# A change to a kernel

A Trainium2 kernel in Tile for eight cores. Each change is traced through the code before it is run; then its result is given, and at the end why.

## The inputs

From the reference program:

~~~python
D_MODEL = 2048
BATCH = 1
SEQ = 256
DEPTH = 1
N_MIXERS = 4
GROUP_WIDTH = D_MODEL // N_MIXERS
N_HEADS_GLA = 4
N_HEADS_GDN = 4
N_POOL_GROUPS = 4
N_HEADS_FOX = 4
HEAD_DIM = GROUP_WIDTH // 4
GLA_KEY_DIM = HEAD_DIM // 2
GLA_GATE_RANK = 16
GLA_GATE_TAU = 16.0
GDN_CONV = 4
POOL_WINDOWS = (2, 4, 8, 16)
POOL_GROUP_DIM = GROUP_WIDTH // N_POOL_GROUPS
CHUNK = 64
FOX_BLOCK = 128
D_FF = 256 * int(math.ceil(8 * D_MODEL / 3 / 256))
FFN_CONV = 3
EPS = 1e-6
IN_SPLITS = (
    N_HEADS_GLA * GLA_KEY_DIM,
    N_HEADS_GLA * GLA_KEY_DIM,
    GROUP_WIDTH,
    GROUP_WIDTH,
    GLA_GATE_RANK,
    3 * GROUP_WIDTH,
    GROUP_WIDTH,
    N_HEADS_GDN,
    N_HEADS_GDN,
    GROUP_WIDTH,
    GROUP_WIDTH,
    GROUP_WIDTH,
    GROUP_WIDTH,
    N_HEADS_FOX,
)
IN_WIDTH = sum(IN_SPLITS)
SPLIT_IDX = tuple(sum(IN_SPLITS[:i + 1]) for i in range(len(IN_SPLITS) - 1))
kernel_name = "hybrid_parallel_heads_block"
~~~

## The kernel

This version passes the check below. Parts that the changes do not touch are left out, as marked.

~~~python
from concourse import mybir
import concourse.bass as bass
import numpy as np
import ml_dtypes
F32 = mybir.dt.float32
BF = mybir.dt.bfloat16
ACT = mybir.ActivationFunctionType
ALU = mybir.AluOpType
AX = mybir.AxisListType
EPS = 1e-6
G8 = [list(range(8))]
def input_shard_spec():
    A = ("core_a", "core_b", "hbm")
    return {
        "w_out": (None, None, A),
        "ffn_w_gate": (None, None, A),
        "ffn_w_up": (None, None, A),
        "ffn_w_down": (None, A, None),
        "ffn_conv_w": (None, None, A),
        "ffn_conv_b": (None, A),
    }
def _consts():
# ... lines 23 to 35 left out
    sel = (j[None, :] - 112) == (i[:, None] % 16)
    late = [sel]
    R, p = i // 16, i % 16
    for tt in range(2):
        for half in range(2):
            m = tt * 64 + (R // 2) * 16 + p
            late.append(((R % 2) == half)[:, None] & (m[:, None] == i[None, :]))
    same = ((i[:, None] // 64) == (i[None, :] // 64)) & ((i[:, None] % 16) == (i[None, :] % 16))
    late.append(same)
    late = np.concatenate([m.astype(np.float32) for m in late], 1)
    pool = np.zeros((4, 128, 384), np.float32)
    t = np.arange(256)
    for gi, win in enumerate((2, 4, 8, 16)):
        M = np.zeros((256, 256), np.float32)
        for tt in range(256):
            lo = max(0, tt - win + 1)
            M[tt, lo:tt + 1] = 1.0 / min(tt + 1, win)
            M[tt, tt] -= 1.0
        MT = M.T
        pool[gi, :, 0:256] = MT[0:128, :]
        pool[gi, :, 256:384] = MT[128:256, 128:256]
    b = ml_dtypes.bfloat16
    return early.astype(b), late.astype(b), pool.astype(b)
def kernel(tc, ins, outs):
    nc = tc.nc
    from contextlib import ExitStack
    with ExitStack() as ctx:
        sb = ctx.enter_context(tc.sbuf_pool(name="sb", bufs=1))
        wk = ctx.enter_context(tc.sbuf_pool(name="wk", bufs=2))
        pp = ctx.enter_context(tc.psum_pool(name="pp", bufs=8))
        ctx.enter_context(tc.manual_schedule(engines={mybir.EngineType.SP}))
        _body(tc, nc, ins, outs, sb, wk, pp)
def _body(tc, nc, ins, outs, sb, wk, pp):
    V, S, GP, PE, SY = nc.vector, nc.scalar, nc.gpsimd, nc.tensor, nc.sync
    pid = nc.partition_id()
    cur_pool = [sb]
    def T(shape, dt=BF, name=None, pool=None, tag=None):
        p = pool if pool is not None else cur_pool[0]
        if tag is not None:
            return p.tile(shape, dt, name=name, tag=tag)
        return p.tile(shape, dt, name=name)
    from contextlib import contextmanager
    @contextmanager
    def scope(name):
        with tc.sbuf_pool(name=name, bufs=1) as p:
            old = cur_pool[0]
            cur_pool[0] = p
            try:
                yield p
            finally:
                cur_pool[0] = old
    early_scope = scope("early")
    ep = early_scope.__enter__()
    cur_pool[0] = sb
    def P(shape, dt=F32, name="ps"):
        return pp.tile(shape, dt, tag="ps", name=name)
    def mm(out, l, r, start=True, stop=True):
        return PE.matmul(out, l, r, start=start, stop=stop)
    early, late, poolc = _consts()
    d_early = nc.inline_tensor(early, name="c_early")
    d_late = nc.inline_tensor(late, name="c_late")
    d_pool = nc.inline_tensor(poolc, name="c_pool")
    crow = T([16, 128], name="crow")
    SY.dma_start(out=crow[:], in_=ins["c"][0].rearrange("(k p) -> k p", p=128))
    cst = T([128, 13 * 128], name="cst")
    SY.dma_start(out=cst[:], in_=d_early[:, :])
    (ident, uinc, ustr, lstr, negu, b16u, b16l, c16u, c16l, c32u, c32l, c64u, c64l) = [cst[:, i * 128:(i + 1) * 128] for i in range(13)]
    wmod = ins["w_mod"][0].rearrange("(k p) n -> p k n", p=128)
    wms = {}
    def load_wm(i):
        wms[i] = T([128, 16, 256], name="wm%d" % i, tag="wm%d" % {1: 0, 0: 1, 2: 0, 4: 1, 3: 2, 5: 3}[i])
        return SY.dma_start(out=wms[i][:], in_=wmod[:, :, bass.ds(pid * 256 + i * 2048, 256)])
    vrow = T([30, 128], name="vrow")
    GP.dma_start(out=vrow[0:16, :], in_=ins["norm_mix"][0].rearrange("(k p) -> k p", p=128))
    for i in range(6):
        GP.dma_start(out=vrow[16 + 2 * i:18 + 2 * i, :], in_=ins["b_mod"][0].rearrange("(k p) -> k p", p=128)[bass.ds(pid * 2 + 16 * i, 2), :])
    GP.dma_start(out=vrow[28:30, :], in_=ins["norm_ffn"][0].rearrange("(k p) -> k p", p=128)[bass.ds(pid * 2, 2), :])
    load_wm(1)
    xt = T([128, 2, 2048], name="xt", pool=ep)
    for tt in range(2):
        SY.dma_start(out=xt[:, tt, :], in_=ins["x"][0, tt * 128:(tt + 1) * 128, :])
    load_wm(0)
    identf = T([128, 128], F32, name="identf")
    V.tensor_copy(identf[:], ident)
    uincf = T([128, 128], F32, name="uincf")
    V.tensor_copy(uincf[:], uinc)
    onesb = T([128, 128], name="onesb")
    GP.memset(onesb[:], 1.0)
    onesf = T([128, 128], F32, name="onesf")
    GP.memset(onesf[:], 1.0)
    mhalf = T([128, 8], F32, name="mhalf")
    GP.memset(mhalf[:], -0.5)
    epsT = T([128, 1], F32, name="epsT")
    GP.memset(epsT[:], EPS)
    cth = T([16, 128], F32, name="cth")
    S.activation(cth[:], crow[:], ACT.Tanh, scale=0.5)
    csr = T([16, 128], F32, name="csr")
    V.scalar_tensor_tensor(out=csr[:], in0=cth[:], scalar=1.0, in1=crow[:], op0=ALU.add, op1=ALU.mult)
    csb = T([16, 128], name="csb")
    V.tensor_scalar(out=csb[:], in0=csr[:], scalar1=0.5, scalar2=None, op0=ALU.mult)
    pc = P([128, 16], BF)
    PE.transpose(pc[:], csb[:], ident[0:16, 0:16])
    cs = T([128, 16], name="cs")
    V.tensor_copy(cs[:], pc[:])
    pv = P([128, 30], BF)
    PE.transpose(pv[:], vrow[:], ident[0:30, 0:30])
    vc = T([128, 30], F32, name="vc")
    V.tensor_copy(vc[:], pv[:])
    def gemv_cols(i):
        pm = P([128, 2])
        for dt in range(2):
            for k in range(16):
                mm(pm[:, dt:dt + 1], wms[i][:, k, dt * 128:(dt + 1) * 128], cs[:, k:k + 1], start=(k == 0), stop=(k == 15))
        o = T([128, 2], F32, name="mod%d" % i)
        V.tensor_tensor(out=o[:], in0=pm[:], in1=vc[:, 16 + 2 * i:18 + 2 * i], op=ALU.add)
        return o
    ssx = T([128, 2], F32, name="ssx")
    junk = T([128, 2048], name="junk", pool=ep)
    xn = T([128, 2, 2048], name="xn", pool=ep)
    rx = T([128, 2], F32, name="rx")
    for tt in range(2):
        S.activation(junk[:], xt[:, tt, :], ACT.Square, accum_out=ssx[:, tt:tt + 1])
    V.tensor_scalar(out=rx[:], in0=ssx[:], scalar1=1.0 / 2048, scalar2=EPS, op0=ALU.mult, op1=ALU.add)
    GP.tensor_tensor(out=rx[:], in0=rx[:], in1=mhalf[:, 0:2], op=ALU.pow)
    for tt in range(2):
        V.tensor_scalar(out=xn[:, tt, :], in0=xt[:, tt, :], scalar1=rx[:, tt:tt + 1], scalar2=None, op0=ALU.mult)
    xT = T([128, 16, 256], name="xT", pool=ep)
    for g in range(4):
        px = P([128, 4, 256], BF)
        for kk in range(4):
            for tt in range(2):
                k = g * 4 + kk
                PE.transpose(px[:, kk, tt * 128:(tt + 1) * 128], xn[:, tt, k * 128:(k + 1) * 128], ident)
        if g % 2 == 0:
            V.tensor_copy(xT[:, g * 4:g * 4 + 4, :], px[:])
        else:
            S.copy(xT[:, g * 4:g * 4 + 4, :], px[:])
    m1 = gemv_cols(1)
    m0 = gemv_cols(0)
    msend = T([128, 4], F32, name="msend")
    V.tensor_copy(msend[:, 0:2], m0[:])
    V.tensor_scalar(out=msend[:, 2:4], in0=m1[:], scalar1=1.0, scalar2=None, op0=ALU.add)
    mall = T([128, 8, 4], F32, name="mall")
    def bcast(dst, src, pat, **kw):
        with tc.collective(replica_groups=G8, shared_outs=[dst], sems=1) as cc:
            (sem,) = cc.sems
            inc = cc.remote_dma_broadcast_einops(dst, src, remote_sem=sem, **pat)
            cc.wait_inc(sem, inc, acquire=[dst])
    bcast(mall[:], msend[:], dict(repeat="R p f -> S p R f"))
    A1 = T([128, 8, 2], F32, name="A1")
    V.tensor_tensor(out=A1[:], in0=mall[:, :, 2:4], in1=vc[:, 0:16].rearrange("p (r d) -> p r d", d=2), op=ALU.mult)
    hT = T([128, 16, 256], name="hT", tag="hT")
    for k in range(16):
        V.tensor_scalar(out=hT[:, k, :], in0=xT[:, k, :], scalar1=A1[:, k // 2, k % 2:k % 2 + 1],
                        scalar2=mall[:, k // 2, k % 2:k % 2 + 1], op0=ALU.mult, op1=ALU.add)
    early_scope.__exit__(None, None, None)
    cur_pool[0] = sb
    wi = T([128, 16, 768], name="wi", tag="wi")
    wsm = T([128, 16, 16], name="wsm")
    win = ins["w_in"][0].rearrange("(k p) n -> p k n", p=128)
    ybuf = T([128, 2, 256], name="ybuf")
    def ldw(c0, n, off):
        SY.dma_start(out=wi[:, :, c0:c0 + n], in_=win[:, :, bass.ds(off, n)])
    def projT(c0, n=128):
        p = P([128, 256])
        for k in range(16):
            mm(p[0:n, :], wi[:, k, c0:c0 + n], hT[:, k, :], start=(k == 0), stop=(k == 15))
        return p
    def projN(c0, n, w=None):
        w = wi if w is None else w
        p = P([128, 2, n])
        for tt in range(2):
            for k in range(16):
                mm(p[:, tt, :], hT[:, k, tt * 128:(tt + 1) * 128], w[:, k, c0:c0 + n], start=(k == 0), stop=(k == 15))
        return p
    def rsq(out, in_, n):
        GP.tensor_tensor(out=out, in0=in_, in1=mhalf[:, 0:n], op=ALU.pow)
    def finish(po, gate, n, cols, y0):
        sq = T([128, n, 128], F32, name="fsq%s" % y0)
        S.activation(sq[:], po[:], ACT.Square)
        ss = T([128, n], F32, name="fss%s" % y0)
        V.reduce_sum(out=ss[:], in_=sq[:], axis=AX.X)
        V.tensor_scalar(out=ss[:], in0=ss[:], scalar1=128 * EPS, scalar2=None, op0=ALU.add)
        rr = T([128, n], F32, name="frr%s" % y0)
        rsq(rr[:], ss[:], n)
        yn = T([128, n, 128], name="fyn%s" % y0)
        pt = P([128, n, 128], BF)
        for j in range(n):
            V.scalar_tensor_tensor(out=yn[:, j, :], in0=po[:, j, :], scalar=rr[:, j:j + 1], in1=gate[:, j, :], op0=ALU.mult, op1=ALU.mult)
            PE.transpose(pt[:, j, :], yn[:, j, :], ident)
        return pt
    def gdn_pool(h):
        ldw_small = SY.dma_start(out=wsm[:, :, 0:8], in_=win[:, :, 3600:3608])
        offs = [1552, 2064, 2576, 3088, 3608]
        for j, o in enumerate(offs):
            ldw(j * 128, 128, h * 128 + o)
        cvr = T([13, 128], name="cvr")
        GP.dma_start(out=cvr[0:12, :], in_=ins["gdn_conv"][0].rearrange("j (s c) -> j s c", s=3)[:, :, bass.ds(h * 128, 128)])
        GP.dma_start(out=cvr[12:13, :], in_=ins["pool_scale"][0:1, bass.ds(h * 128, 128)])
        al = T([128, 2], name="al")
        GP.dma_start(out=al[:, 0:1], in_=ins["gdn_a_log"][0:1, bass.ds(h, 1)].broadcast_to([128, 1]))
        GP.dma_start(out=al[:, 1:2], in_=ins["gdn_dt_bias"][0:1, bass.ds(h, 1)].broadcast_to([128, 1]))
        nw = T([128, 128], name="gnw")
        GP.dma_start(out=nw[:], in_=ins["gdn_norm"][0:1, :].broadcast_to([128, 128]))
        wg = T([128, 128], name="pwg")
        GP.dma_start(out=wg[:], in_=ins["pool_w"][0].rearrange("g c d -> (g c) d")[bass.ds(h * 128, 128), :])
        pmt = T([128, 384], name="pmt")
        GP.dma_start(out=pmt[:], in_=d_pool[:, :, :].rearrange("g c d -> (g c) d")[bass.ds(h * 128, 128), :])
        pcv = P([128, 13], BF)
        PE.transpose(pcv[:], cvr[:], ident[0:13, 0:13])
        cv = T([128, 13], F32, name="cv")
        V.tensor_copy(cv[:], pcv[:])
        dg = T([128, 12, 128], name="dg")
        for j in range(12):
            V.tensor_scalar(out=dg[:, j, :], in0=ident, scalar1=cv[:, j:j + 1], scalar2=None, op0=ALU.mult)
        ealog = T([128, 1], F32, name="ealog")
        S.activation(ealog[:], al[:, 0:1], ACT.Exp)
        alf = T([128, 1], F32, name="alf")
        V.tensor_copy(alf[:], al[:, 1:2])
        nw2 = T([128, 128], F32, name="gnw2")
        V.tensor_scalar(out=nw2[:], in0=nw[:], scalar1=0.5 * 128 ** 0.5, scalar2=None, op0=ALU.mult)
        pba = projN(0, 8, wsm)
        ba = T([128, 2, 8], F32, name="ba")
        V.tensor_copy(ba[:], pba[:])
        bs = T([128, 2], F32, name="bs")
        as_ = T([128, 2], F32, name="as_")
        V.tensor_copy(bs[:].unsqueeze(2), ba[:, :, bass.ds(h, 1)])
        V.tensor_copy(as_[:].unsqueeze(2), ba[:, :, bass.ds(h + 4, 1)])
        sp = T([128, 2], F32, name="sp")
        S.activation(sp[:], as_[:], ACT.Softplus, bias=alf[:])
        g = T([128, 2], F32, name="g")
        V.tensor_scalar(out=g[:], in0=sp[:], scalar1=ealog[:, 0:1], scalar2=-1.0, op0=ALU.mult, op1=ALU.mult)
        bt = T([128, 2], F32, name="bt")
        S.activation(bt[:], bs[:], ACT.Tanh, scale=0.5)
        beta = T([128, 2], F32, name="beta")
        V.tensor_scalar(out=beta[:], in0=bt[:], scalar1=0.5, scalar2=0.5, op0=ALU.mult, op1=ALU.add)
        hbeta = T([128, 2], F32, name="hbeta")
        V.tensor_scalar(out=hbeta[:], in0=beta[:], scalar1=0.5, scalar2=None, op0=ALU.mult)
# ... lines 274 to 277 left out
        for tt in range(2):
# ... lines 279 to 282 left out
        GR = T([128, 2, 128], F32, name="GR")
        V.tensor_copy(GR[:], pg[:])
        tmp = T([128, 2, 128], F32, name="gtmp")
        V.tensor_tensor(out=tmp[:], in0=GR[:], in1=identf[:].unsqueeze(1).broadcast_to([128, 2, 128]), op=ALU.mult)
        gc = T([128, 2], F32, name="gc")
        V.reduce_sum(out=gc[:], in_=tmp[:], axis=AX.X)
        D1 = T([128, 2, 128], F32, name="D1")
        D2 = T([128, 2, 128], F32, name="D2")
        for tt in range(2):
# ... lines 292 to 297 left out
        EG = T([128, 128], name="EG")
# ... lines 299 to 304 left out
        V.tensor_tensor(out=bg[:], in0=egc[:], in1=beta[:, 1:2], op=ALU.mult)
        bc2 = lambda m: m.unsqueeze(1).broadcast_to([128, 2, 128])
        G3 = T([128, 2, 128], F32, name="G3")
        GP.tensor_tensor(out=G3[:], in0=E1[:], in1=bc2(uinc), op=ALU.mult)
        G1 = T([128, 2, 128], F32, name="G1")
        V.tensor_tensor(out=G1[:], in0=E1[:], in1=pb[:], op=ALU.mult)
        V.tensor_tensor(out=G1[:], in0=G1[:], in1=bc2(ustr), op=ALU.mult)
        G2 = T([128, 2, 128], F32, name="G2")
        for tt in range(2):
# ... lines 314 to 327 left out
        V.tensor_tensor(out=sq2[:], in0=s2[:, 0:2, :], in1=s2[:, 0:2, :], op=ALU.mult)
# ... lines 329 to 333 left out
        V.tensor_scalar(out=ssb[:], in0=pss[:], scalar1=4 * EPS, scalar2=None, op0=ALU.add)
# ... lines 335 to 342 left out
        V.tensor_tensor(out=qk[:], in0=s2[:, 0:2, :], in1=prow[:].rearrange("p (s a) t -> p s (a t)", s=2), op=ALU.mult)
# ... lines 344 to 347 left out
        V.scalar_tensor_tensor(out=gate[:], in0=gth[:], scalar=1.0, in1=pgt[:], op0=ALU.add, op1=ALU.mult)
        GP.tensor_tensor(out=gate[:], in0=gate[:], in1=bc2(nw2[:]), op=ALU.mult)
# ... lines 350 to 358 left out
        py = P([128, 256])
# ... lines 360 to 362 left out
        for tt in range(2):
# ... lines 364 to 370 left out
        for tt in range(2):
            S.activation(vb[:, tt, :], pn[:, 2 + tt, :], ACT.Copy, scale=hbeta[:, tt:tt + 1])
        qg = T([128, 128], name="qg")
        GP.tensor_tensor(out=qg[:], in0=qk[:, 0, 128:256], in1=EG[:], op=ALU.mult)
        ML = [None, None]
        AT = T([128, 2, 128], name="AT")
        XY = [None, None]
# ... lines 378 to 383 left out
        for tt in range(2):
# ... lines 385 to 418 left out
        for l in range(3):
            nxy = []
            for tt in range(2):
# ... lines 422 to 433 left out
                V.tensor_tensor(out=x2[:, 0:n, :], in0=xy[tt][:, 0:n, :], in1=pr[:, 2:2 + n, :], op=ALU.subtract)
                nxy.append(x2[:])
            xy = nxy
        X = [xy[tt][:, 0, :] for tt in range(2)]
# ... lines 438 to 440 left out
        vn0 = T([128, 128], name="vn0")
        S.copy(vn0[:], pu0[:])
        pw = P([128, 128])
        mm(pw[:], kbg[:], X[1])
        nwT = T([128, 128], name="nwT")
        V.tensor_scalar(out=nwT[:], in0=pw[:], scalar1=-1.0, scalar2=None, op0=ALU.mult)
        pS = P([128, 128])
        mm(pS[:], kS[:], vn0[:])
        S1 = T([128, 128], name="S1")
        S.copy(S1[:], pS[:])
        mm(po[:, 0, :], AT[:, 0, :], vn0[:])
        pu1 = P([128, 128])
        mm(pu1[:], X[1], vb[:, 1, :], stop=False)
        mm(pu1[:], nwT[:], S1[:], start=False)
        vn1 = T([128, 128], name="vn1")
        S.copy(vn1[:], pu1[:])
        mm(po[:, 1, :], qg[:], S1[:], stop=False)
        mm(po[:, 1, :], AT[:, 1, :], vn1[:], start=False)
        pt = finish(po, gate, 2, None, "g")
        S.copy(ybuf[:, 0, :], pt[:].rearrange("p a b -> p (a b)"))
    def gla(i2):
        SY.dma_start(out=wsm[:], in_=win[:, :, 1536:1552])
        ldw(0, 128, i2 * 128)
        ldw(128, 128, i2 * 128 + 256)
        ldw(256, 256, i2 * 256 + 512)
        ldw(512, 256, i2 * 256 + 1024)
        wlr = T([16, 128], name="wlr")
        GP.dma_start(out=wlr[:], in_=ins["gla_w_lr"][0][:, bass.ds(i2 * 128, 128)])
        blr = T([1, 128], name="blr")
        GP.dma_start(out=blr[:], in_=ins["gla_b_lr"][0:1, bass.ds(i2 * 128, 128)])
        nw = T([128, 128], name="lnw")
        GP.dma_start(out=nw[:], in_=ins["gla_norm"][0:1, :].broadcast_to([128, 128]))
        nw2 = T([128, 128], F32, name="lnw2")
        V.tensor_scalar(out=nw2[:], in0=nw[:], scalar1=0.5 * 128 ** 0.5, scalar2=None, op0=ALU.mult)
        pbl = P([128, 1], BF)
        PE.transpose(pbl[:], blr[:], ident[0:1, 0:1])
        nbl = T([128, 1], F32, name="nbl")
        V.tensor_scalar(out=nbl[:], in0=pbl[:], scalar1=-1.0, scalar2=None, op0=ALU.mult)
        plr = P([16, 256])
        for k in range(16):
            mm(plr[:], wsm[:, k, :], hT[:, k, :], start=(k == 0), stop=(k == 15))
        lr = T([16, 256], name="lr")
        S.copy(lr[:], plr[:])
        pz = P([128, 256])
        mm(pz[:], wlr[:], lr[:])
        sp = T([128, 256], F32, name="lsp")
        S.activation(sp[:], pz[:], ACT.Softplus, scale=-1.0, bias=nbl[:])
        ones256 = T([128, 256], F32, name="ones256")
        V.memset(ones256[:], 1.0)
        C = T([128, 256], F32, name="C")
        V.tensor_tensor_scan(out=C[:], data0=ones256[:], data1=sp[:], initial=0.0, op0=ALU.mult, op1=ALU.add)
        Eq = T([128, 384], F32, name="Eq")
        Cb = C[:].rearrange("p (b s) -> p b s", s=32)
        mid = Cb[:, :, 15:16]
        V.tensor_tensor(out=Eq[:, 0:256].rearrange("p (b s) -> p b s", s=32), in0=Cb, in1=mid.broadcast_to([128, 8, 32]), op=ALU.subtract)
        V.tensor_scalar(out=Eq[:, 256:384], in0=C[:, 128:256], scalar1=C[:, 127:128], scalar2=None, op0=ALU.subtract)
        V.tensor_scalar(out=Eq[:, 0:256], in0=Eq[:, 0:256], scalar1=-960.0, scalar2=None, op0=ALU.max)
# ... lines 498 to 501 left out
        V.tensor_scalar(out=Ek[:, 8, :], in0=C[:, 0:128], scalar1=C[:, 127:128], scalar2=None, op0=ALU.subtract)
# ... lines 503 to 513 left out
        V.tensor_tensor(out=qh[:, 0:256], in0=Eqb[:, 0:256], in1=qT[:], op=ALU.mult)
        V.tensor_tensor(out=qh[:, 256:384], in0=Eqb[:, 256:384], in1=qT[:, 128:256], op=ALU.mult)
        kh = T([128, 9, 128], name="kh")
        for tt in range(2):
            V.tensor_tensor(out=kh[:, tt * 4:tt * 4 + 4, :], in0=Ekb[:, tt * 4:tt * 4 + 4, :],
                            in1=kT[:, tt * 128:(tt + 1) * 128].unsqueeze(1).broadcast_to([128, 4, 128]), op=ALU.mult)
        V.tensor_tensor(out=kh[:, 8, :], in0=Ekb[:, 8, :], in1=kT[:, 0:128], op=ALU.mult)
        pvv = projN(256, 256)
        vv = T([128, 2, 256], name="lv")
        S.copy(vv[:], pvv[:])
        pg = projN(512, 256)
        gth = T([128, 2, 256], F32, name="lgth")
        S.activation(gth[:], pg[:], ACT.Tanh, scale=0.5)
        gate = T([128, 4, 128], F32, name="lgate")
        for u in range(2):
            V.scalar_tensor_tensor(out=gate[:, 2 * u:2 * u + 2, :], in0=gth[:, :, u * 128:(u + 1) * 128], scalar=1.0, in1=pg[:, :, u * 128:(u + 1) * 128], op0=ALU.add, op1=ALU.mult)
        GP.tensor_tensor(out=gate[:], in0=gate[:], in1=nw2[:].unsqueeze(1).broadcast_to([128, 4, 128]), op=ALU.mult)
        po = P([128, 4, 128], name="lpo")
        for u in range(2):
# ... lines 533 to 538 left out
            at = T([128, 3, 128], name="lat%d" % u)
            V.tensor_tensor(out=at[:, 0:2, :], in0=pa[:, 0:2, :], in1=uinc.unsqueeze(1).broadcast_to([128, 2, 128]), op=ALU.mult)
            S.copy(at[:, 2, :], pa[:, 2, :])
            vs = slice(u * 128, (u + 1) * 128)
            mm(po[:, 2 * u, :], at[:, 0, :], vv[:, 0, vs])
            mm(po[:, 2 * u + 1, :], at[:, 2, :], vv[:, 0, vs], stop=False)
            mm(po[:, 2 * u + 1, :], at[:, 1, :], vv[:, 1, vs], start=False)
        pt = finish(po, gate, 4, None, "l")
        S.copy(ybuf[:].rearrange("p a b -> p (a b)"), pt[:].rearrange("p a b -> p (a b)"))
    def fox(i2):
        SY.dma_start(out=wsm[:, :, 0:4], in_=win[:, :, 5656:5660])
        ldw(0, 256, i2 * 256 + 4120)
        ldw(256, 256, i2 * 256 + 4632)
        ldw(512, 256, i2 * 256 + 5144)
        fb = T([128, 4], name="fb")
        GP.dma_start(out=fb[:], in_=ins["fox_f_bias"][0:1, :].broadcast_to([128, 4]))
        pf = projN(0, 4, wsm)
        ff = T([128, 2, 4], F32, name="ff")
        V.tensor_tensor(out=ff[:], in0=pf[:], in1=fb[:].unsqueeze(1).broadcast_to([128, 2, 4]), op=ALU.add)
        fs = T([128, 2, 2], F32, name="fs")
        V.tensor_copy(fs[:], ff[:, :, bass.ds(i2 * 2, 2)])
        sp = T([128, 2, 2], F32, name="fsp")
        S.activation(sp[:], fs[:], ACT.Softplus, scale=-1.0)
        spb = T([128, 4, 128], F32, name="spb")
        for u in range(2):
            for tt in range(2):
                V.tensor_scalar(out=spb[:, u * 2 + tt, :], in0=onesf[:], scalar1=sp[:, tt, u:u + 1], scalar2=None, op0=ALU.mult)
        qT, kT = [], []
        for u in range(2):
            p = projT(u * 128)
            q = T([128, 256], name="fq%d" % u)
            S.activation(q[:], p[:], ACT.Copy, scale=128 ** -0.5)
            qT.append(q)
            p = projT(256 + u * 128)
            q = T([128, 256], name="fk%d" % u)
            V.tensor_copy(q[:], p[:])
            kT.append(q)
        pvv = projN(512, 256)
        vv = T([128, 2, 256], name="fv")
        S.copy(vv[:], pvv[:])
        for u in range(2):
            pT = T([128, 3, 128], name="fpT%d" % u)
            ptp = P([128, 3, 128], BF)
            for qt in range(2):
# ... lines 583 to 586 left out
                if qt == 1:
                    mm(pl[:, 128:256], spb[:, u * 2, :], onesf[:], start=False, stop=False)
                    mm(pl[:, 128:256], spb[:, u * 2 + 1, :], uincf[:], start=False, stop=False)
                mm(pl[:, n - 128:n], ident, negu, start=False)
# ... lines 591 to 599 left out
                if qt == 0:
                    PE.transpose(ptp[:, 0, :], pe[:, 0:128], ident)
                else:
                    PE.transpose(ptp[:, 1, :], pe[:, 0:128], ident)
                    PE.transpose(ptp[:, 2, :], pe[:, 128:256], ident)
            V.tensor_copy(pT[:], ptp[:])
            po = P([128, 256])
# ... lines 607 to 609 left out
            mm(po[:, 128:256], vv[:, 1, vs], pT[:, 2, :], start=False)
            S.copy(ybuf[:, u, :], po[:])
    with tc.If(pid < 4) as c1:
        with scope("armG"):
            gdn_pool(pid % 4)
    with c1.Else():
        with tc.If(pid < 6) as c2:
            with scope("armL"):
                gla(pid % 2)
        with c2.Else():
            with scope("armF"):
                fox(pid % 2)
    wo = T([128, 16, 256], name="wo")
    load_wm(2)
    SY.dma_start(out=wo[:], in_=ins["w_out"][0].rearrange("(k p) n -> p k n", p=128))
    xo = T([128, 2, 256], name="xo")
    SY.dma_start(out=xo[:], in_=ins["x"][0].rearrange("(tt p) n -> p tt n", p=128)[:, :, bass.ds(pid * 256, 256)])
    load_wm(4)
    load_wm(3)
    cwr = T([24, 128], name="cwr")
    V.memset(cwr[:], 0.0)
    for j in range(3):
        GP.dma_start(out=cwr[6 * j:6 * j + 5, :], in_=ins["ffn_conv_w"][0][j, 0:640].rearrange("(n p) -> n p", p=128))
        GP.dma_start(out=cwr[6 * j + 5:6 * j + 6, 0:64], in_=ins["ffn_conv_w"][0][j:j + 1, 640:704])
    GP.dma_start(out=cwr[18:23, :], in_=ins["ffn_conv_b"][0][0:640].rearrange("(n p) -> n p", p=128))
    GP.dma_start(out=cwr[23:24, 0:64], in_=ins["ffn_conv_b"][0:1, 640:704])
    lt = T([128, 240 + 5 * 128], name="lt")
    SY.dma_start(out=lt[:], in_=d_late[:, :])
    b5 = T([1, 256], name="b5")
    GP.dma_start(out=b5[:], in_=ins["b_mod"][0:1, bass.ds(pid * 256 + 5 * 2048, 256)])
    wg = T([128, 16, 704], name="wg")
    wu = T([128, 16, 704], name="wu")
    wd = T([128, 6, 2048], name="wd", tag="wi")
    gsrc = ins["ffn_w_gate"][0].rearrange("(k p) n -> p k n", p=128)
    usrc = ins["ffn_w_up"][0].rearrange("(k p) n -> p k n", p=128)
    for k0 in range(0, 16, 4):
        SY.dma_start(out=wg[:, k0:k0 + 4, :], in_=gsrc[:, k0:k0 + 4, :])
        SY.dma_start(out=wu[:, k0:k0 + 4, :], in_=usrc[:, k0:k0 + 4, :])
    for k in range(5):
        SY.dma_start(out=wd[:, k, :], in_=ins["ffn_w_down"][0, k * 128:(k + 1) * 128, :])
    SY.dma_start(out=wd[0:64, 5, :], in_=ins["ffn_w_down"][0, 640:704, :])
    load_wm(5)
    nfb = T([128, 512], name="nfb")
    for tt in range(2):
        for q in range(4):
            GP.dma_start(out=nfb[tt * 64 + q * 16:tt * 64 + q * 16 + 16, :], in_=ins["norm_final"][q * 512:(q + 1) * 512].unsqueeze(0).broadcast_to([16, 512]))
    post_scope = scope("post")
    post_scope.__enter__()
    yall = T([128, 8, 2, 256], name="yall")
    bcast(yall[:], ybuf[:], dict(repeat="R p a f -> S p R a f"))
    m2 = gemv_cols(2)
    m4 = gemv_cols(4)
    m3 = gemv_cols(3)
    A2 = T([128, 2], F32, name="A2")
    V.scalar_tensor_tensor(out=A2[:], in0=m4[:], scalar=1.0, in1=vc[:, 28:30], op0=ALU.add, op1=ALU.mult)
    pxo = P([128, 2, 256], BF)
    for dt in range(2):
        for tt in range(2):
            PE.transpose(pxo[:, dt, tt * 128:(tt + 1) * 128], xo[:, tt, dt * 128:(dt + 1) * 128], ident)
    xoT = T([128, 2, 256], name="xoT")
    V.tensor_copy(xoT[:], pxo[:])
    korder = [(4 + r, 8 + r) for r in range(4)] + [(0, 1), (2, 3)] + [(12, 13), (14, 15)]
    pw = P([128, 2, 256])
    for dt in range(2):
        n = 0
        for r in range(8):
            for a in range(2):
                mm(pw[:, dt, :], wo[:, korder[r][a], dt * 128:(dt + 1) * 128], yall[:, r, a, :], start=(n == 0), stop=(n == 15))
                n += 1
    x1 = T([128, 2, 256], F32, name="x1")
    for dt in range(2):
        V.scalar_tensor_tensor(out=x1[:, dt, :], in0=pw[:, dt, :], scalar=m2[:, dt:dt + 1], in1=xoT[:, dt, :], op0=ALU.mult, op1=ALU.add)
    xs = T([128, 2, 258], name="xs")
    for dt in range(2):
        V.tensor_scalar(out=xs[:, dt, 0:256], in0=x1[:, dt, :], scalar1=A2[:, dt:dt + 1], scalar2=None, op0=ALU.mult)
        V.tensor_copy(xs[:, dt, 256:257], m3[:, dt:dt + 1])
        V.tensor_copy(xs[:, dt, 257:258], m3[:, dt:dt + 1])
    x1q = T([128, 2, 256], name="x1q")
    S.activation(x1q[:], x1[:], ACT.Square)
# ... lines 689 to 691 left out
    for tt in range(2):
        for dt in range(2):
            mm(pss[:, tt:tt + 1], x1q[:, dt, tt * 128:(tt + 1) * 128], onesb[:, 0:1], start=(dt == 0), stop=(dt == 1))
    ssr = T([128, 2], F32, name="ssr")
    V.tensor_copy(ssr[:], pss[:])
# ... lines 697 to 699 left out
    for tt in range(2):
        for dt in range(2):
            PE.transpose(px1[:, tt, dt * 128:(dt + 1) * 128], x1[:, dt, tt * 128:(tt + 1) * 128], identf[:])
    x1n = T([128, 512], name="x1n")
    V.tensor_copy(x1n[:], px1[:].rearrange("p a b -> p (a b)"))
# ... lines 705 to 709 left out
    r5 = T([1, 256], name="r5")
    V.tensor_tensor(out=r5[:], in0=pr5[:], in1=b5[:], op=ALU.add)
    r5all = T([1, 8, 256], name="r5all")
    bcast(r5all[:], r5[:], dict(repeat="R p f -> S p R f"))
    g2b = T([128, 2048], name="g2b")
    for q in range(4):
        p = P([128, 512])
        mm(p[:], onesb[0:1, :], r5all[:].rearrange("p a b -> p (a b)")[:, q * 512:(q + 1) * 512])
        S.copy(g2b[:, q * 512:(q + 1) * 512], p[:])
    pcw = P([128, 24], BF)
    PE.transpose(pcw[:], cwr[:], ident[0:24, 0:24])
    cw = T([128, 24], F32, name="cw")
    V.tensor_copy(cw[:], pcw[:])
    sw = T([128, 6], F32, name="sw")
    V.tensor_tensor(out=sw[:], in0=cw[:, 0:6], in1=cw[:, 6:12], op=ALU.add)
    V.tensor_tensor(out=sw[:], in0=sw[:], in1=cw[:, 12:18], op=ALU.add)
    rs2 = T([128, 2], F32, name="rs2")
    V.reduce_sum(out=rs2[:], in_=ssall[:].rearrange("p r t -> p t r"), axis=AX.X)
    V.tensor_scalar(out=rs2[:], in0=rs2[:], scalar1=1.0 / 2048, scalar2=EPS, op0=ALU.mult, op1=ALU.add)
    rsq(rs2[:], rs2[:], 2)
    prs = P([128, 256])
    drs = T([128, 2, 128], F32, name="drs")
    for tt in range(2):
        V.tensor_scalar(out=drs[:, tt, :], in0=identf[:], scalar1=rs2[:, tt:tt + 1], scalar2=None, op0=ALU.mult)
        mm(prs[:, tt * 128:(tt + 1) * 128], onesf[:], drs[:, tt, :])
    rst = T([128, 256], F32, name="rst")
    V.tensor_copy(rst[:], prs[:])
    actT = T([128, 6, 256], name="actT")
    for f in range(6):
        m = 128 if f < 5 else 64
        pgt = P([128, 257])
        pup = P([128, 257])
        for (pt_, w) in ((pgt, wg), (pup, wu)):
            for k in range(16):
                mm(pt_[0:m, :], w[:, k, f * 128:f * 128 + m], hall[:, k // 2, k % 2, 0:257], start=(k == 0), stop=(k == 15))
        gp = wk.tile([128, 258], F32, name="gp")
        V.tensor_tensor(out=gp[0:m, 2:258], in0=pgt[0:m, 0:256], in1=rst[0:m, :], op=ALU.mult)
        bgu = wk.tile([128, 2], F32, name="bgu")
        V.tensor_copy(bgu[0:m, 0:1], pgt[0:m, 256:257])
        V.tensor_copy(bgu[0:m, 1:2], pup[0:m, 256:257])
        V.tensor_scalar(out=gp[0:m, 0:2], in0=bgu[0:m, 0:1].broadcast_to([m, 2]), scalar1=-1.0, scalar2=None, op0=ALU.mult)
        bb = wk.tile([128, 1], F32, name="bb")
        V.scalar_tensor_tensor(out=bb[0:m], in0=bgu[0:m, 0:1], scalar=sw[0:m, f:f + 1], in1=cw[0:m, 18 + f:19 + f], op0=ALU.mult, op1=ALU.add)
        t1 = wk.tile([128, 256], F32, name="t1")
        V.tensor_scalar(out=t1[0:m], in0=gp[0:m, 0:256], scalar1=cw[0:m, f:f + 1], scalar2=None, op0=ALU.mult)
        V.scalar_tensor_tensor(out=t1[0:m], in0=gp[0:m, 1:257], scalar=cw[0:m, 6 + f:7 + f], in1=t1[0:m], op0=ALU.mult, op1=ALU.add)
        V.scalar_tensor_tensor(out=t1[0:m], in0=gp[0:m, 2:258], scalar=cw[0:m, 12 + f:13 + f], in1=t1[0:m], op0=ALU.mult, op1=ALU.add)
        sl = wk.tile([128, 256], F32, name="sl")
        S.activation(sl[0:m], t1[0:m], ACT.Silu, bias=bb[0:m])
        uu = wk.tile([128, 256], F32, name="uu")
        V.tensor_tensor(out=uu[0:m], in0=pup[0:m, 0:256], in1=rst[0:m, :], op=ALU.mult)
        V.scalar_tensor_tensor(out=actT[0:m, f, :], in0=uu[0:m], scalar=bgu[0:m, 1:2], in1=sl[0:m], op0=ALU.add, op1=ALU.mult)
    pbuf = T([128, 2, 2048], name="pbuf")
    recv = T([128, 2, 2048], name="recv")
    for tt in range(2):
        ps = []
        for q in range(4):
            p = P([128, 512])
            for f in range(6):
                m = 128 if f < 5 else 64
                mm(p[:], actT[0:m, f, tt * 128:(tt + 1) * 128], wd[0:m, f, q * 512:(q + 1) * 512], start=(f == 0), stop=(f == 5))
            V.tensor_tensor(out=pbuf[:, tt, q * 512:(q + 1) * 512], in0=p[:], in1=g2b[:, q * 512:(q + 1) * 512], op=ALU.mult)
        bcast(recv[:, tt, :], pbuf[:, tt, :], dict(rearrange="R (S p) f -> S (R p) f"))
    pf = P([128, 512])
    for tt in range(2):
        for half in range(2):
            j = tt * 2 + half
            sel2 = lt[:, 240 + j * 128:240 + (j + 1) * 128]
            if tt == 0:
                mm(pf[:, half * 256:(half + 1) * 256], sel2, x1r[:, 0:256], start=(half == 0), stop=False)
            else:
                mm(pf[:, half * 256:(half + 1) * 256], sel2, x1r[:, 256:512], start=False, stop=False)
    for tt in range(2):
        for q in range(4):
            c = tt * 4 + q
            mm(pf[:], lt[:, 112 - 16 * c:240 - 16 * c], recv[:, tt, q * 512:(q + 1) * 512], start=False, stop=(c == 7))
    fsq = T([128, 512], F32, name="fsq")
    fss = T([128, 1], F32, name="fss")
    S.activation(fsq[:], pf[:], ACT.Square, accum_out=fss[:])
    samef = T([128, 128], F32, name="samef")
    V.tensor_copy(samef[:], lt[:, 240 + 512:240 + 640])
    pfs = P([128, 1])
    mm(pfs[:], samef[:], fss[:])
    fr = T([128, 1], F32, name="fr")
    S.activation(fr[:], pfs[:], ACT.Ln, scale=1.0 / 2048, bias=epsT[:])
    S.activation(fr[:], fr[:], ACT.Exp, scale=-0.5)
    ot = T([128, 512], name="ot")
    V.scalar_tensor_tensor(out=ot[:], in0=pf[:], scalar=fr[:, 0:1], in1=nfb[:], op0=ALU.mult, op1=ALU.mult)
# ... lines 798 to 800 left out
    for tt in range(2):
# ... lines 802 to 806 left out
~~~

## The check

Each version is built for the chip and then run in the instruction-level simulator with its race detector on. The run must end, and the outputs must be finite and agree with the reference within bounds. A version can fail by a data race, a semaphore race, a deadlock, NaN or inf, wrong values, a read of memory that it has not written, or a refusal by the build. The simulator fills memory that was never written with NaN and refuses most reads of bytes that still belong to an earlier tile. Tile gives a tile its slot at its first write; tiles of one tag take their slots in the order in which the code first writes them, while other ready work may be reordered; a deadlock over slots is found when the kernel is built.

## Change 1, to the kernel above

~~~diff
--- before.py
+++ after.py
@@ -42,6 +42,7 @@
             late.append(((R % 2) == half)[:, None] & (m[:, None] == i[None, :]))
     same = ((i[:, None] // 64) == (i[None, :] // 64)) & ((i[:, None] % 16) == (i[None, :] % 16))
     late.append(same)
+    late.append(((i[None, :] // 16) % 4) == i[:, None])
     late = np.concatenate([m.astype(np.float32) for m in late], 1)
     pool = np.zeros((4, 128, 384), np.float32)
     t = np.arange(256)
@@ -63,7 +64,7 @@
         sb = ctx.enter_context(tc.sbuf_pool(name="sb", bufs=1))
         wk = ctx.enter_context(tc.sbuf_pool(name="wk", bufs=2))
         pp = ctx.enter_context(tc.psum_pool(name="pp", bufs=8))
-        ctx.enter_context(tc.manual_schedule(engines={mybir.EngineType.SP}))
+        ctx.enter_context(tc.manual_schedule(engines={mybir.EngineType.SP, mybir.EngineType.Pool}))
         _body(tc, nc, ins, outs, sb, wk, pp)
 def _body(tc, nc, ins, outs, sb, wk, pp):
     V, S, GP, PE, SY = nc.vector, nc.scalar, nc.gpsimd, nc.tensor, nc.sync
@@ -98,7 +99,7 @@
     crow = T([16, 128], name="crow")
     SY.dma_start(out=crow[:], in_=ins["c"][0].rearrange("(k p) -> k p", p=128))
     cst = T([128, 13 * 128], name="cst")
-    SY.dma_start(out=cst[:], in_=d_early[:, :])
+    SY.dma_start(out=cst[:, 0:128], in_=d_early[:, 0:128])
     (ident, uinc, ustr, lstr, negu, b16u, b16l, c16u, c16l, c32u, c32l, c64u, c64l) = [cst[:, i * 128:(i + 1) * 128] for i in range(13)]
     wmod = ins["w_mod"][0].rearrange("(k p) n -> p k n", p=128)
     wms = {}
@@ -106,27 +107,27 @@
         wms[i] = T([128, 16, 256], name="wm%d" % i, tag="wm%d" % {1: 0, 0: 1, 2: 0, 4: 1, 3: 2, 5: 3}[i])
         return SY.dma_start(out=wms[i][:], in_=wmod[:, :, bass.ds(pid * 256 + i * 2048, 256)])
     vrow = T([30, 128], name="vrow")
-    GP.dma_start(out=vrow[0:16, :], in_=ins["norm_mix"][0].rearrange("(k p) -> k p", p=128))
-    for i in range(6):
-        GP.dma_start(out=vrow[16 + 2 * i:18 + 2 * i, :], in_=ins["b_mod"][0].rearrange("(k p) -> k p", p=128)[bass.ds(pid * 2 + 16 * i, 2), :])
-    GP.dma_start(out=vrow[28:30, :], in_=ins["norm_ffn"][0].rearrange("(k p) -> k p", p=128)[bass.ds(pid * 2, 2), :])
     load_wm(1)
+    SY.dma_start(out=vrow[0:16, :], in_=ins["norm_mix"][0].rearrange("(k p) -> k p", p=128))
+    SY.dma_start(out=vrow[16:28, :].rearrange("(i r d) p -> i r d p", i=6, r=1), in_=ins["b_mod"][0].rearrange("(i r d p) -> i r d p", p=128, d=2, r=8)[:, bass.ds(pid, 1)])
+    SY.dma_start(out=vrow[28:30, :], in_=ins["norm_ffn"][0].rearrange("(k p) -> k p", p=128)[bass.ds(pid * 2, 2), :])
     xt = T([128, 2, 2048], name="xt", pool=ep)
     for tt in range(2):
         SY.dma_start(out=xt[:, tt, :], in_=ins["x"][0, tt * 128:(tt + 1) * 128, :])
     load_wm(0)
+    SY.dma_start(out=cst[:, 128:1664], in_=d_early[:, 128:1664])
     identf = T([128, 128], F32, name="identf")
     V.tensor_copy(identf[:], ident)
     uincf = T([128, 128], F32, name="uincf")
     V.tensor_copy(uincf[:], uinc)
     onesb = T([128, 128], name="onesb")
-    GP.memset(onesb[:], 1.0)
+    V.memset(onesb[:], 1.0)
     onesf = T([128, 128], F32, name="onesf")
-    GP.memset(onesf[:], 1.0)
+    V.memset(onesf[:], 1.0)
     mhalf = T([128, 8], F32, name="mhalf")
-    GP.memset(mhalf[:], -0.5)
+    V.memset(mhalf[:], -0.5)
     epsT = T([128, 1], F32, name="epsT")
-    GP.memset(epsT[:], EPS)
+    V.memset(epsT[:], EPS)
     cth = T([16, 128], F32, name="cth")
     S.activation(cth[:], crow[:], ACT.Tanh, scale=0.5)
     csr = T([16, 128], F32, name="csr")
@@ -225,22 +226,24 @@
             PE.transpose(pt[:, j, :], yn[:, j, :], ident)
         return pt
     def gdn_pool(h):
-        ldw_small = SY.dma_start(out=wsm[:, :, 0:8], in_=win[:, :, 3600:3608])
+        SY.dma_start(out=wsm[:, :, 0:8], in_=win[:, :, 3600:3608])
+        cvr = T([13, 128], name="cvr", pool=sb)
+        al = T([128, 2], name="al", pool=sb)
+        nw = T([128, 128], name="gnw", pool=sb)
+        wg = T([128, 128], name="pwg", pool=sb)
+        pmt = T([128, 384], name="pmt", pool=sb)
         offs = [1552, 2064, 2576, 3088, 3608]
-        for j, o in enumerate(offs):
-            ldw(j * 128, 128, h * 128 + o)
-        cvr = T([13, 128], name="cvr")
-        GP.dma_start(out=cvr[0:12, :], in_=ins["gdn_conv"][0].rearrange("j (s c) -> j s c", s=3)[:, :, bass.ds(h * 128, 128)])
-        GP.dma_start(out=cvr[12:13, :], in_=ins["pool_scale"][0:1, bass.ds(h * 128, 128)])
-        al = T([128, 2], name="al")
-        GP.dma_start(out=al[:, 0:1], in_=ins["gdn_a_log"][0:1, bass.ds(h, 1)].broadcast_to([128, 1]))
-        GP.dma_start(out=al[:, 1:2], in_=ins["gdn_dt_bias"][0:1, bass.ds(h, 1)].broadcast_to([128, 1]))
-        nw = T([128, 128], name="gnw")
-        GP.dma_start(out=nw[:], in_=ins["gdn_norm"][0:1, :].broadcast_to([128, 128]))
-        wg = T([128, 128], name="pwg")
-        GP.dma_start(out=wg[:], in_=ins["pool_w"][0].rearrange("g c d -> (g c) d")[bass.ds(h * 128, 128), :])
-        pmt = T([128, 384], name="pmt")
-        GP.dma_start(out=pmt[:], in_=d_pool[:, :, :].rearrange("g c d -> (g c) d")[bass.ds(h * 128, 128), :])
+        for j in (1, 0, 2, 3, 4):
+            ldw(j * 128, 128, h * 128 + offs[j])
+            if j == 1:
+                SY.dma_start(out=cvr[0:12, :], in_=ins["gdn_conv"][0].rearrange("j (s c) -> j s c", s=3)[:, :, bass.ds(h * 128, 128)])
+                SY.dma_start(out=cvr[12:13, :], in_=ins["pool_scale"][0:1, bass.ds(h * 128, 128)])
+                SY.dma_start(out=al[:, 0:1], in_=ins["gdn_a_log"][0:1, bass.ds(h, 1)].broadcast_to([128, 1]))
+                SY.dma_start(out=al[:, 1:2], in_=ins["gdn_dt_bias"][0:1, bass.ds(h, 1)].broadcast_to([128, 1]))
+            if j == 3:
+                SY.dma_start(out=nw[:], in_=ins["gdn_norm"][0:1, :].broadcast_to([128, 128]))
+                SY.dma_start(out=wg[:], in_=ins["pool_w"][0].rearrange("g c d -> (g c) d")[bass.ds(h * 128, 128), :])
+                SY.dma_start(out=pmt[:], in_=d_pool[:, :, :].rearrange("g c d -> (g c) d")[bass.ds(h * 128, 128), :])
         pcv = P([128, 13], BF)
         PE.transpose(pcv[:], cvr[:], ident[0:13, 0:13])
         cv = T([128, 13], F32, name="cv")
@@ -464,12 +467,12 @@
         ldw(128, 128, i2 * 128 + 256)
         ldw(256, 256, i2 * 256 + 512)
         ldw(512, 256, i2 * 256 + 1024)
-        wlr = T([16, 128], name="wlr")
-        GP.dma_start(out=wlr[:], in_=ins["gla_w_lr"][0][:, bass.ds(i2 * 128, 128)])
-        blr = T([1, 128], name="blr")
-        GP.dma_start(out=blr[:], in_=ins["gla_b_lr"][0:1, bass.ds(i2 * 128, 128)])
-        nw = T([128, 128], name="lnw")
-        GP.dma_start(out=nw[:], in_=ins["gla_norm"][0:1, :].broadcast_to([128, 128]))
+        wlr = T([16, 128], name="wlr", pool=sb)
+        SY.dma_start(out=wlr[:], in_=ins["gla_w_lr"][0][:, bass.ds(i2 * 128, 128)])
+        blr = T([1, 128], name="blr", pool=sb)
+        SY.dma_start(out=blr[:], in_=ins["gla_b_lr"][0:1, bass.ds(i2 * 128, 128)])
+        nw = T([128, 128], name="lnw", pool=sb)
+        SY.dma_start(out=nw[:], in_=ins["gla_norm"][0:1, :].broadcast_to([128, 128]))
         nw2 = T([128, 128], F32, name="lnw2")
         V.tensor_scalar(out=nw2[:], in0=nw[:], scalar1=0.5 * 128 ** 0.5, scalar2=None, op0=ALU.mult)
         pbl = P([128, 1], BF)
@@ -550,8 +553,8 @@
         ldw(0, 256, i2 * 256 + 4120)
         ldw(256, 256, i2 * 256 + 4632)
         ldw(512, 256, i2 * 256 + 5144)
-        fb = T([128, 4], name="fb")
-        GP.dma_start(out=fb[:], in_=ins["fox_f_bias"][0:1, :].broadcast_to([128, 4]))
+        fb = T([128, 4], name="fb", pool=sb)
+        SY.dma_start(out=fb[:], in_=ins["fox_f_bias"][0:1, :].broadcast_to([128, 4]))
         pf = projN(0, 4, wsm)
         ff = T([128, 2, 4], F32, name="ff")
         V.tensor_tensor(out=ff[:], in0=pf[:], in1=fb[:].unsqueeze(1).broadcast_to([128, 2, 4]), op=ALU.add)
@@ -628,15 +631,14 @@
     load_wm(3)
     cwr = T([24, 128], name="cwr")
     V.memset(cwr[:], 0.0)
-    for j in range(3):
-        GP.dma_start(out=cwr[6 * j:6 * j + 5, :], in_=ins["ffn_conv_w"][0][j, 0:640].rearrange("(n p) -> n p", p=128))
-        GP.dma_start(out=cwr[6 * j + 5:6 * j + 6, 0:64], in_=ins["ffn_conv_w"][0][j:j + 1, 640:704])
-    GP.dma_start(out=cwr[18:23, :], in_=ins["ffn_conv_b"][0][0:640].rearrange("(n p) -> n p", p=128))
-    GP.dma_start(out=cwr[23:24, 0:64], in_=ins["ffn_conv_b"][0:1, 640:704])
-    lt = T([128, 240 + 5 * 128], name="lt")
+    SY.dma_start(out=cwr[0:15, :], in_=ins["ffn_conv_w"][0][:, 0:640].rearrange("j (n p) -> j n p", p=128))
+    SY.dma_start(out=cwr[15:18, 0:64], in_=ins["ffn_conv_w"][0][:, 640:704])
+    SY.dma_start(out=cwr[18:23, :], in_=ins["ffn_conv_b"][0][0:640].rearrange("(n p) -> n p", p=128))
+    SY.dma_start(out=cwr[23:24, 0:64], in_=ins["ffn_conv_b"][0:1, 640:704])
+    lt = T([128, 240 + 6 * 128], name="lt")
     SY.dma_start(out=lt[:], in_=d_late[:, :])
     b5 = T([1, 256], name="b5")
-    GP.dma_start(out=b5[:], in_=ins["b_mod"][0:1, bass.ds(pid * 256 + 5 * 2048, 256)])
+    SY.dma_start(out=b5[:], in_=ins["b_mod"][0:1, bass.ds(pid * 256 + 5 * 2048, 256)])
     wg = T([128, 16, 704], name="wg")
     wu = T([128, 16, 704], name="wu")
     wd = T([128, 6, 2048], name="wd", tag="wi")
@@ -649,10 +651,8 @@
         SY.dma_start(out=wd[:, k, :], in_=ins["ffn_w_down"][0, k * 128:(k + 1) * 128, :])
     SY.dma_start(out=wd[0:64, 5, :], in_=ins["ffn_w_down"][0, 640:704, :])
     load_wm(5)
-    nfb = T([128, 512], name="nfb")
-    for tt in range(2):
-        for q in range(4):
-            GP.dma_start(out=nfb[tt * 64 + q * 16:tt * 64 + q * 16 + 16, :], in_=ins["norm_final"][q * 512:(q + 1) * 512].unsqueeze(0).broadcast_to([16, 512]))
+    nfr = T([4, 512], name="nfr")
+    SY.dma_start(out=nfr[:], in_=ins["norm_final"].rearrange("(q f) -> q f", q=4))
     post_scope = scope("post")
     post_scope.__enter__()
     yall = T([128, 8, 2, 256], name="yall")
@@ -721,8 +721,13 @@
     cw = T([128, 24], F32, name="cw")
     V.tensor_copy(cw[:], pcw[:])
     sw = T([128, 6], F32, name="sw")
-    V.tensor_tensor(out=sw[:], in0=cw[:, 0:6], in1=cw[:, 6:12], op=ALU.add)
-    V.tensor_tensor(out=sw[:], in0=sw[:], in1=cw[:, 12:18], op=ALU.add)
+    V.tensor_tensor(out=sw[:, 0:5], in0=cw[:, 0:5], in1=cw[:, 5:10], op=ALU.add)
+    V.tensor_tensor(out=sw[:, 0:5], in0=sw[:, 0:5], in1=cw[:, 10:15], op=ALU.add)
+    V.tensor_tensor(out=sw[:, 5:6], in0=cw[:, 15:16], in1=cw[:, 16:17], op=ALU.add)
+    V.tensor_tensor(out=sw[:, 5:6], in0=sw[:, 5:6], in1=cw[:, 17:18], op=ALU.add)
+    def tap(j, f, m):
+        c = 5 * j + f if f < 5 else 15 + j
+        return cw[0:m, c:c + 1]
     rs2 = T([128, 2], F32, name="rs2")
     V.reduce_sum(out=rs2[:], in_=ssall[:].rearrange("p r t -> p t r"), axis=AX.X)
     V.tensor_scalar(out=rs2[:], in0=rs2[:], scalar1=1.0 / 2048, scalar2=EPS, op0=ALU.mult, op1=ALU.add)
@@ -751,14 +756,18 @@
         bb = wk.tile([128, 1], F32, name="bb")
         V.scalar_tensor_tensor(out=bb[0:m], in0=bgu[0:m, 0:1], scalar=sw[0:m, f:f + 1], in1=cw[0:m, 18 + f:19 + f], op0=ALU.mult, op1=ALU.add)
         t1 = wk.tile([128, 256], F32, name="t1")
-        V.tensor_scalar(out=t1[0:m], in0=gp[0:m, 0:256], scalar1=cw[0:m, f:f + 1], scalar2=None, op0=ALU.mult)
-        V.scalar_tensor_tensor(out=t1[0:m], in0=gp[0:m, 1:257], scalar=cw[0:m, 6 + f:7 + f], in1=t1[0:m], op0=ALU.mult, op1=ALU.add)
-        V.scalar_tensor_tensor(out=t1[0:m], in0=gp[0:m, 2:258], scalar=cw[0:m, 12 + f:13 + f], in1=t1[0:m], op0=ALU.mult, op1=ALU.add)
+        V.tensor_scalar(out=t1[0:m], in0=gp[0:m, 0:256], scalar1=tap(0, f, m), scalar2=None, op0=ALU.mult)
+        V.scalar_tensor_tensor(out=t1[0:m], in0=gp[0:m, 1:257], scalar=tap(1, f, m), in1=t1[0:m], op0=ALU.mult, op1=ALU.add)
+        V.scalar_tensor_tensor(out=t1[0:m], in0=gp[0:m, 2:258], scalar=tap(2, f, m), in1=t1[0:m], op0=ALU.mult, op1=ALU.add)
         sl = wk.tile([128, 256], F32, name="sl")
         S.activation(sl[0:m], t1[0:m], ACT.Silu, bias=bb[0:m])
         uu = wk.tile([128, 256], F32, name="uu")
         V.tensor_tensor(out=uu[0:m], in0=pup[0:m, 0:256], in1=rst[0:m, :], op=ALU.mult)
         V.scalar_tensor_tensor(out=actT[0:m, f, :], in0=uu[0:m], scalar=bgu[0:m, 1:2], in1=sl[0:m], op0=ALU.add, op1=ALU.mult)
+    pnf = P([128, 512])
+    mm(pnf[:], lt[0:4, 880:1008], nfr[:])
+    nfb = T([128, 512], name="nfb")
+    S.copy(nfb[:], pnf[:])
     pbuf = T([128, 2, 2048], name="pbuf")
     recv = T([128, 2, 2048], name="recv")
     for tt in range(2):
~~~

### Trace

1. Hunks in order.
 - `_consts`: `late` gains one [128,128] mask.
 - `manual_schedule` now also names Pool.
 - `cst` is loaded in two DMAs, columns 0:128 and 128:1664.
 - `vrow`: eight GP DMAs become three SY DMAs, the middle one through a 4-D view of rows 16:28.
 - `onesb`, `onesf`, `mhalf`, `epsT`: memset by V.
 - `gdn_pool`, `gla`, `fox`: small tiles move to `pool=sb`, their loads to SY; `wi` blocks load in order 1,0,2,3,4.
 - `cwr`: new row layout, SY loads; `lt` is 128 columns wider; `b5` goes to SY.
 - `nfb` loads are replaced by `nfr` [4,512].
 - `sw` and `tap` index `cw` by the new layout.
 - `pnf`, a new PSUM tile of tag "ps", makes `nfb` by a matmul.

2. Is the new mask where `lt[0:4, 880:1008]` reads it? `sel` is subtracted against 112 and read up to 240, so it has 240 columns. Four half masks and `same` take 240+5·128 = 880. The new mask is columns 880:1008, and `lt` is 240+768 = 1008 wide, the width of `d_late`. The old read `lt[:, 240 + 512:240 + 640]` still meets `same`. The definition of `i` is left out, but `same` uses it as a 128-long index in both positions.

3. Does the matmul rebuild `nfb`? Row q of the mask is one at column m where (m//16)%4 = q. Output row 0 takes q=0, row 17 takes q=1, row 64 takes q=0, row 127 takes 7%4=3. The old loop put q at rows tt·64+q·16 to +15, which is the same. `nfr` row q is `norm_final[q*512:(q+1)*512]`. One product with 1.0 per output is exact in fp32 and again exact in bf16. Both operands start at partition 0 with K=4; the output is 512 fp32, one full bank, with start and stop both set. ScalarE reads PSUM and writes SBUF, which is legal.

4. Does `pnf` upset the eight slots? It follows the f loop's `pgt`/`pup` pairs and precedes the eight `p` tiles. Its inputs are DMA loads with no dependence on later PSUM tiles, and its single reader `S.copy` frees it. No held tile waits behind it. `nfb` is now allocated in the post scope, is written before the final product, and is released with it.

5. `cwr` layout. Source `"j (n p) -> j n p"` is 3·5 rows of 128, and row 5j+n goes to `cwr[0:15]`. Tails go to `cwr[15:18, 0:64]`, row 15+j; bias goes to 18:23 and 23. After the transpose, tap(0,0) is column 0, tap(1,2) is column 7, tap(2,4) is column 14, tap(2,5) is column 17. `sw[:, 0:5]` adds 0:5, 5:10, 10:15; `sw[:, 5:6]` adds 15, 16, 17. The bias read `cw[0:m, 18 + f:19 + f]` is unchanged. Unwritten halves hold zero from `V.memset(cwr[:], 0.0)`, and Tile orders those writes before the DMAs. Every printed use of the old columns was changed.

6. `vrow` source. `b_mod[0]` has 12288 = 6·8·2·128 elements. Entry (i, pid, d, p) is i·2048+pid·256+d·128+p. The old row was pid·2+16i+d, times 128: the same. For pid=7, i=5 the last row starts at 10240+1792+128 = 12160 and ends at 12288, in bounds. Destination row 16+2i+d agrees with `vc[:, 16 + 2 * i:18 + 2 * i]`.

7. `vrow` destination. `vrow[16:28, :].rearrange("(i r d) p -> i r d p", i=6, r=1)` has steps of two rows (6), then r with count 1, one row (2), one element (128). The Trainium skill's DMA page says an SBUF side whose non-leading dim steps whole partitions builds, but mis-addresses because partition comes from dim 0. Would d=1 land 128 elements on inside partition 16+2i? That would leave rows 17,19,… unwritten, and the transpose would then read NaN. However the split undoes exactly: 2 rows × 6 with 1 row × 2 is a uniform step of one row, count 12, so the view covers the same 12 rows in the same order as the plain slice. It is not the page's permuted `p k f` form. Whether the builder folds the dims before lowering is not shown by the printed lines, so this stays a risk rather than a finding.

8. Do SY loads need a cast? The DMA page allows casts only from GpSimd. `vrow`, `al`, `fb`, `cwr` are bf16. `al` is copied to F32 as `alf` after loading, and `x`, `c` and the weights already load to bf16 tiles by SY, which fits bf16 inputs throughout. The input dtypes themselves are not printed. Broadcast sources are allowed, since a source may repeat.

9. Split `cst`. Column block 0 is `ident`, read by the first transposes; `uinc` and the rest lie in 128:1664. `V.tensor_copy(uincf[:], uinc)` reads 128:256, comes after the second DMA in the code, and Tile gives it the wait. The parts are disjoint and together reach 13·128 = 1664.

10. Could SP in program order hang? Its new loads write fresh tiles of `sb` without earlier holders. In the G arm the blocks 1,0,2,3,4 still cover `wi` 0:640, and `cvr`, `al` follow block 1; all precede their readers in the code. `load_wm(2)` waits for `gemv_cols(1)`, whose inputs were queued earlier. `wd` under tag "wi" waits for the arms' readers of `wi`, whose loads are also earlier. No SP item waits on a later one.

11. Could Pool in program order hang? The printed Pool work is the `pow` calls, `G3`, the gate products, `qg`, and whatever the collectives place there. Each takes values made earlier in the code. All eight cores meet the printed `bcast` calls in one order, outside the arms: mall, yall, r5all, then recv 0 and 1; lines around 689 to 709 are left out. An order equal to the code's adds no edge against it. The Pool `pow` in-place calls keep their semaphores from Tile.

12. New engines for memset: V may write bf16 and F32 SBUF. `mhalf` on V is read by Pool, a cross-engine dependency that Tile orders.

13. Arm tiles in `sb`: each has its own name, is written inside the arm that reads it, and nothing outside the arm reads it. Growth there is about 2.5 KiB, `nfr` adds 1 KiB, `lt` adds 256 bytes, and `nfb` moves to post. Large `sb` tiles (wm 32, wi 24, wg+wu 44, hT 8, wo 8 KiB) plus the rest and `wk` come to about 141 KiB. Post's printed tiles are about 58 KiB with `hall`, against about 208 usable, so it likely fits.

14. Weighing. Values, indices, slots and queue order all close. The riskiest new access is the 4-D `vrow` destination; the slice `vrow[16:28, :]`, whose split dims fold back to one row step, is what speaks for it. If it failed, NaN or an unwritten read at the transpose would come first. Forecast: the version is expected to pass.

Verdict before the run: it passes the check (chance of passing: 72 in 100).

### Result

The version read memory that it had not written, or went out of bounds.

~~~text
concourse.bass_interp.WorkerFailure: Worker process crashed during simulation: 1 (exit code 1), 2 (exit code 1), 3 (exit code 1), 4 (exit code 1), 5 (exit code 1), 6 (exit code 1), 7 (exit code 1), 8 (exit code 1)
Worker 1 raised ValueError: vrow_119: access pattern [[256, 6], [1, 256]] at element offset 2048, with 2-byte elements, spans bytes [0, 512) of each partition, counted from the tensor's first byte there, but the tensor's bytes there are [0, 256). On trn2 a run past the end does not wrap into the next partition: it lands on whatever is allocated after the tensor in the same one. Keep the access inside the tensor, or allocate one tensor that covers the whole range
(The other workers' errors are in this exception's `raised`, and on stderr.)
~~~

## Trying a fix

Step 7 raised this fault and dismissed it. Offset 2048 is row 16 of `vrow`; [256, 6] is `i`, and `d` with `p` became [1, 256], 512 bytes in a 256-byte row. The plain slice keeps all 12 rows in dim 0.

~~~diff
--- before.py
+++ after.py
@@ -110,5 +110,5 @@
     load_wm(1)
     SY.dma_start(out=vrow[0:16, :], in_=ins["norm_mix"][0].rearrange("(k p) -> k p", p=128))
-    SY.dma_start(out=vrow[16:28, :].rearrange("(i r d) p -> i r d p", i=6, r=1), in_=ins["b_mod"][0].rearrange("(i r d p) -> i r d p", p=128, d=2, r=8)[:, bass.ds(pid, 1)])
+    SY.dma_start(out=vrow[16:28, :], in_=ins["b_mod"][0].rearrange("(i r d p) -> i r d p", p=128, d=2, r=8)[:, bass.ds(pid, 1)])
     SY.dma_start(out=vrow[28:30, :], in_=ins["norm_ffn"][0].rearrange("(k p) -> k p", p=128)[bass.ds(pid * 2, 2), :])
     xt = T([128, 2, 2048], name="xt", pool=ep)
~~~

The destination becomes 12 rows of 128 elements, each inside its partition, and the source still runs in the order i, d, p. Unequal ranks already pass at `cvr[0:12, :]`, whose source has three dims. The new risk is that `d` and `p` of the source are contiguous, as `n` and `p` are at `cwr[0:15, :]`. Later lines, the Pool order among them, have not yet been simulated. A pass is likely. Chance of passing: 82 in 100.

The patched version passed the check.

The pass confirms that the plain slice `vrow[16:28, :]` takes the 4-D source with every value where `gemv_cols` reads it; it does not show what a chip does, since the patched version was not run on one. The patch cures the fault, adds no order and gives up nothing: the three SY loads of `vrow` stay. The other merged row loads, `cwr[0:15, :]` and `cwr[15:18, 0:64]`, already have plain destinations and need no mending.

## Why change 1 failed

The Trainium skill's DMA page has the rule that decides the case: the partition comes from dim 0 alone, and later steps stay inside it. The message and that page both say that a run past the row does not wrap.

By that page a chip would put the data in the wrong bytes: rows 17, 19, …, 27 would miss their bias, and 256 bytes after `vrow` would be overwritten in partitions 16, 18, …, 26 (not run on a chip).

In the original kernel, six separate two-row DMAs kept dim 0 at one row.

The trace in hindsight. Step 7 met the right line, cited the right rule and even derived the unwritten rows. It then set the rule aside because the split amounts to a uniform row step with count 12, and left only as a risk whether the builder folds the dims that way.

That fold needs i and d merged, and the message shows that they were not. It was d and p that became [1, 256]: over d and p both sides are contiguous. Covering the same rows as the plain slice did not help the split view: the patched version, which differs only in using the slice itself, passes. The permuted form was only the page's example.

Step 14 repeated the same argument as the closing evidence. Its fallback, NaN or an unwritten read at the transpose, was also late: the message stops at the DMA's own access pattern.

To carry over. When several SBUF row loads are merged into one DMA through a split partition axis, write out the steps and check that no dim after the first steps a partition and that each run fits one row of the tile. Do not count on a fold by the builder that the printed lines do not show.
